# A change to a kernel

A Trainium2 kernel in raw Bass. Each change is traced through the code before it is run; then its result is given, and at the end why.

## The inputs

From the reference program:

~~~python
D_MODEL = 1024
BATCH = 1
SEQ = 1024
DEPTH = 1
DEC_BATCH = 1
DEC_SEQ = 32
PAST_LEN = 512
CHUNK = 64
N_META = 16
D_RG = 1024
N_RG_HEADS = 16
RG_HEAD_DIM = D_RG // N_RG_HEADS
RG_CONV = 4
RG_C = 8.0
D_CV = 1024
CV_CONV = 31
D_MIX = D_RG + D_CV
D_IN = 2 * D_RG + 3 * D_CV
EPS = 1e-6
kernel_name = 'hymba_rglru_conformer_stream_step'
_drawn_inputs = setup_inputs
def setup_inputs(seed: int = 0) -> dict:
    key = jax.random.key(seed)
    ks = jax.random.split(key, 24)
    f32 = jnp.float32
    nrm = lambda k, s, sc: jax.random.normal(k, s, f32) * sc
    u = jax.random.uniform(ks[12], (DEPTH, D_RG), f32, 0.9, 0.999)
    a0 = u ** (1.0 / RG_C)
    lam = jnp.log(a0) - jnp.log1p(-a0)
    return {
        'x_prompt': nrm(ks[0], (BATCH, SEQ, D_MODEL), 1.0),
        'x_sample': nrm(ks[1], (DEC_BATCH, DEC_SEQ, D_MODEL), 1.0),
        'state_rg_h': nrm(ks[2], (DEPTH, DEC_BATCH, D_RG), 0.5),
        'state_rg_conv': nrm(ks[3], (DEPTH, DEC_BATCH, RG_CONV - 1, D_RG), 1.0),
        'state_cv_conv': nrm(ks[4], (DEPTH, DEC_BATCH, CV_CONV - 1, D_CV), 0.5),
        'meta_tokens': nrm(ks[5], (N_META, D_MODEL), 1.0),
        'pre_norm_g': 1.0 + nrm(ks[6], (DEPTH, D_MODEL), 0.02),
        'w_in': nrm(ks[7], (DEPTH, D_MODEL, D_IN), D_MODEL ** -0.5),
        'rg_conv_w': nrm(ks[8], (DEPTH, RG_CONV, D_RG), RG_CONV ** -0.5),
        'rg_conv_b': nrm(ks[9], (DEPTH, D_RG), 0.02),
        'rg_wa': nrm(ks[10], (DEPTH, N_RG_HEADS, RG_HEAD_DIM, RG_HEAD_DIM), RG_HEAD_DIM ** -0.5),
        'rg_ba': nrm(ks[11], (DEPTH, D_RG), 0.02),
        'rg_wx': nrm(ks[13], (DEPTH, N_RG_HEADS, RG_HEAD_DIM, RG_HEAD_DIM), RG_HEAD_DIM ** -0.5),
        'rg_bx': nrm(ks[14], (DEPTH, D_RG), 0.02),
        'rg_lambda': lam,
        'cv_conv_w': nrm(ks[15], (DEPTH, CV_CONV, D_CV), CV_CONV ** -0.5),
        'cv_conv_b': nrm(ks[16], (DEPTH, D_CV), 0.02),
        'cv_ln_g': 1.0 + nrm(ks[17], (DEPTH, D_CV), 0.02),
        'cv_ln_b': nrm(ks[18], (DEPTH, D_CV), 0.02),
        'cv_w_pw2': nrm(ks[19], (DEPTH, D_CV, D_CV), D_CV ** -0.5),
        'cv_b_pw2': nrm(ks[20], (DEPTH, D_CV), 0.02),
        'w_out': nrm(ks[21], (DEPTH, D_MIX, D_MODEL), D_MIX ** -0.5),
        'post_norm_g': 1.0 + nrm(ks[22], (DEPTH, D_MODEL), 0.02),
    }
def setup_inputs(seed=0):
    import zlib
    import numpy as np
    out = dict(_drawn_inputs(seed))
    spreads = {}
    factors = {'rg_ba': 8.0,
     'rg_bx': 8.0,
     'cv_conv_b': 2.737,
     'cv_ln_g': 4.788,
     'cv_ln_b': 5.623,
     'cv_b_pw2': 3.459,
     'post_norm_g': 3.99}
    for name, (base, spread) in spreads.items():
        noise = np.random.default_rng([zlib.crc32(name.encode()), seed]).standard_normal(out[name].shape)
        drawn = base * np.exp(spread * noise) if base else spread * noise
        out[name] = __import__('jax').numpy.asarray(drawn.astype(out[name].dtype))
    for name, factor in factors.items():
        out[name] = (out[name] * factor).astype(out[name].dtype)
    return out
~~~

## The kernel

This version passes the check below. Parts that the changes do not touch are left out, as marked.

~~~python
from contextlib import ExitStack
import numpy as np
import concourse.bass as bass
from concourse import mybir
from concourse.alu_op_type import AluOpType as ALU
F32 = mybir.dt.float32
F32R = mybir.dt.float32r
ACT = mybir.ActivationFunctionType
P = 128
D = 1024
KT = D // P
META, SEQ, DEC = 16, 1024, 32
T = META + SEQ + DEC
TO = SEQ + DEC
EPS = 1e-6
XCH = [(0, 358), (358, 358), (716, 356)]
OCH = 352
assert sum(n for _, n in XCH) == T and 3 * OCH == TO
RW = 4
# ... lines 20 to 22 left out
R_CH = R_LEN // 3
# ... lines 24 to 26 left out
CW = 31
CPAD = CW - 1
V_SAMPLE_IN = CPAD + META + SEQ + CPAD
V_IN = V_SAMPLE_IN + DEC
C_LEN = SEQ + CPAD + DEC
C_SAMPLE = SEQ + CPAD
C_CH = C_LEN // 3
assert 3 * C_CH == C_LEN and META + C_LEN + CPAD == V_IN
P_CW, P_RW, P_RB, P_BA, P_BX, P_LAM, P_CB, P_LG, P_LB, P_B2, P_PG, P_H0, P_RS, P_CS = (
    0, 31, 35, 36, 37, 38, 39, 40, 41, 42, 43, 44, 45, 48)
PAR = P_CS + CPAD
Q_CW, Q_BA, Q_BX, Q_SP, Q_NSP = PAR, PAR + CW, PAR + CW + 1, PAR + CW + 2, PAR + CW + 3
PARQ = Q_NSP + 1
# ... lines 40 to 44 left out
ORDER = {s: i for i, s in enumerate(SECTIONS)}
# ... lines 46 to 55 stand in the diff
          w_in, rg_conv_w, rg_conv_b, rg_wa, rg_ba, rg_wx, rg_bx, rg_lambda, cv_conv_w, cv_conv_b,
# ... lines 57 to 59 left out
    def take(nbytes):
        at = top[0]
        top[0] = at + (nbytes + 31) // 32 * 32
        assert top[0] <= nc.sbuf_usable_end, (top[0], nc.sbuf_usable_end)
        return at
    def at(name, shape, dt, offset):
# ... lines 66 to 78 stand in the diff
    w_lo = new("w_lo", [2, KT, P], F32R)
    w2_at = take(2 * 4 * D)
    w2_hi = at("w2_hi", [KT, P], F32R, w2_at)
    w2_lo = at("w2_lo", [KT, P], F32R, w2_at + 4 * D)
    par = new("par", [KT, PARQ])
    ident = new("ident", [P])
    mean_w = new("mean_w", [P])
    eps_col = new("eps_col", [1])
    WHI = [w_hi[:, 0], w_hi[:, 1], w2_hi[:, :, :]]
    WLO = [w_lo[:, 0], w_lo[:, 1], w2_lo[:, :, :]]
# ... lines 89 to 100 left out
    g_bcast = put("g_bcast", [D])
# ... lines 102 to 124 left out
    tanh_g = put("tanh_g", [T])
    cv_in = put("cv_in", [2, V_IN])
    acc = put("acc", [C_LEN])
    csum = put("csum", [C_LEN])
# ... lines 129 to 140 stand in the diff
    put3, _ = phase(arena + 4 * KT * TO)
    o_t = put3("o_t", [KT, TO])
    ssq = put3("ssq", [TO])
    rs_o = put3("rs_o", [3, 9])
    x_res = at("x_res", [2, D], F32, wstage_at)
    y_out = at("y_out", [2, D], F32, w2_at)
    ps = nc.alloc_psum_tensor("ps", [P, 8, 512], F32)
# ... lines 148 to 150 left out
    with ctx:
        def sem(name):
            return ctx.enter_context(nc.semaphore(name))
        x_loaded = [sem(f"x_loaded{i}") for i in range(4)]
        g_loaded = sem("g_loaded")
# ... lines 156 to 164 left out
        x_lo = sem("x_lo")
        par_turned = sem("par_turned")
        par_ready = sem("par_ready")
        der = sem("der")
        der_exp = sem("der_exp")
        pads = sem("pads")
        w_loaded = [sem("w_loaded0"), sem("w_loaded1")]
        sp_steps = sem("sp_steps")
        w_his = sem("w_his")
        w_los = sem("w_los")
        proj = sem("proj")
        g_read = sem("g_read")
        v_copied = sem("v_copied")
        one_added = sem("one_added")
# ... lines 179 to 183 left out
        gates_read = sem("gates_read")
# ... lines 185 to 213 left out
        mean_done = sem("mean_done")
# ... lines 215 to 220 stand in the diff
        ln_silu = sem("ln_silu")
        v_hi = sem("v_hi")
        v_lo = [sem("v_lo0"), sem("v_lo1")]
# ... lines 224 to 230 left out
        yh = sem("yh")
        yl = sem("yl")
# ... lines 233 to 255 left out
        NX = len(x_tiles)
# ... lines 257 to 268 left out
        def _(sp):
            def load_x(t):
                for row, src, r0, n in x_tiles[t]:
                    if t >= 4:
                        sp.wait_ge(x_normed, t - 3)
                    sp.dma_start(x_in[row:row + n, t % 4, :], src[r0:r0 + n, :]).then_inc(x_loaded[t % 4], 16)
            def load_w(slot, src):
                sp.dma_start(wstage[:, slot], src).then_inc(w_loaded[slot], 16)
            def w_in_cols(s, c):
# ... lines 278 to 287 stand in the diff
                load_x(t)
            sp.wait_ge(w_los, 1)
            load_w(0, w_in_cols("x", 0))
            sp.wait_ge(w_los, 2)
            load_w(1, w_in_cols("v", 1))
            sp.wait_ge(w_los, 3)
# ... lines 294 to 323 left out
            sp.wait_ge(w_los, N_IN)
# ... lines 325 to 329 left out
            sp.wait_ge(sgc_out, 16 * KT)
            sp.wait_ge(ln_rstd, 1)
            for h in range(2):
                sp.dma_start(silu_l[:, h], silu_spill[h]).then_inc(silu_loaded[h], 16)
            sp.wait_ge(w_los, N_PW + 1)
            load_w(0, w_pw_v[:, :, 2 * P:3 * P])
            sp.wait_ge(w_los, N_PW + 2)
            load_w(1, w_pw_v[:, :, 3 * P:4 * P])
            with sp.Fori(0, 2) as p:
                for h in range(2):
                    sp.wait_ge(yc, p * 2 + h + 1)
                    after_reg_wait()
                    sp.dma_start(silu_l[:, h], silu_spill[bass.ds(p * 2 + h + 2, 1)])\
                        .then_inc(silu_loaded[h], 16)
                    sp.wait_ge(w_los, p * 2 + N_PW + 3 + h)
                    after_reg_wait()
                    load_w(h, w_pw_v[:, :, bass.ds(p * (2 * P) + (h + 4) * P, P)])
            sp.wait_ge(y_done, 2 * KT)
            sp.dma_start(yr_spill[KT - 1], y_rg[:, :]).then_inc(yr_out, 16)
            sp.wait_ge(yr_out, 16 * KT)
            sp.wait_ge(h_saved, 2 * KT)
            sp.dma_start(yr[:, :, :], yr_spill.rearrange("k p t -> p k t")).then_inc(yr_in, 16)
            for h in range(2):
                sp.wait_ge(yc, 4 + h + 1)
                sp.dma_start(silu_l[:, h], silu_spill[6 + h]).then_inc(silu_loaded[h], 16)
                sp.wait_ge(w_los, N_PW + 7 + h)
                load_w(h, w_out_v[:, (1 - h) * KT:(2 - h) * KT, 0:P])
            with sp.Fori(1, KT) as e:
                for h in range(2):
                    sp.wait_ge(w_los, N_OUT + 2 * e - 1 + h)
                    after_reg_wait()
                    load_w(h, w_out_v[:, (1 - h) * KT:(2 - h) * KT, bass.ds(e * P, P)])
            sp.wait_ge(w_los, N_OUT + 2 * KT)
            flat = [t for j in out_tiles for t in j]
            for n, (c0, rows) in enumerate(flat[:2]):
                sp.dma_start(x_res[0:rows, n], xp_v[c0:c0 + rows, :]).then_inc(xr_loaded[n], 16)
            for n, (c0, rows) in enumerate(flat):
                dst, r0 = (y_prompt[0], c0) if c0 < SEQ else (y_sample[0], 0)
                sp.wait_ge(y_ready, n + 1)
                sp.dma_start(dst[r0:r0 + rows, :], y_out[0:rows, n % 2]).then_inc(y_stored[n % 2], 16)
# ... lines 370 to 376 left out
        def _(pool):
# ... lines 378 to 392 left out
            TT = pool.tensor_tensor
            def take_wait():
                pool.sem_inc(pool_steps, 1)
            def w_lo_part(slot, stage, n):
                pool.wait_ge(w_his, n)
                TT(WLO[slot], wstage[:, stage], WHI[slot], ALU.subtract).then_inc(w_los, 1)
# ... lines 399 to 419 left out
            def tile(c, b, fst, second):
# ... lines 421 to 430 left out
                if not fst:
# ... lines 432 to 434 left out
                    else:
                        pool.wait_ge(csummed, c - 1)
                        take_wait()
                        TT(csum[:, :].rearrange("p (a n) -> p a n", a=1), csum[:, :].rearrange("p (a n) -> p a n", a=1),
                           conv_out[:, bass.ds(c, 1), :], ALU.add).then_inc(csummed, 1)
            w_lo_part(0, 0, 1)
            w_lo_part(1, 1, 2)
            w_lo_part(2, 0, 3)
            pool.wait_ge(par_turned, 1)
            pool.memset(rg_in[:, 0:RPAD], 0.0).then_inc(pads, 1)
            pool.memset(rg_in[:, R_SAMPLE_IN + DEC:R_IN + 1], 0.0).then_inc(pads, 1)
# ... lines 446 to 453 stand in the diff
            tile(2, 0, False, False)
            with pool.Fori(1, KT // 2 - 1) as i:
                tile(i * 2 + 1, 1, False, False)
                tile(i * 2 + 2, 0, False, False)
# ... lines 458 to 472 stand in the diff
                                (rg_c_s[0, 0], O_RS, RPAD), (cv_c_p[0, 0], O_CP, CPAD),
                                (cv_c_s[0, 0], O_CS, CPAD)):
                pool.dma_start(dst, state_rows[row:row + n, :]).then_inc(st_out, 16)
            pool.wait_ge(st_out, 16 * 6)
        @block.tensor
        def _(pe):
# ... lines 479 to 482 left out
            def chunk(s, j, bank=None):
                bank = (BANK[s] + j) % 8 if bank is None else bank
                c0, n = (META + j * OCH, OCH) if s in ("gr", "gc") else XCH[j]
                w = WSLOT[s]
                for k in range(KT):
                    mm = product(ps[:, bank, 0:n], WHI[w][:, k], WLO[w][:, k],
                                 act_hi[:, k, c0:c0 + n], act_lo[:, k, c0:c0 + n], k == 0, k == KT - 1)
                mm.then_inc(proj, 1)
# ... lines 491 to 500 stand in the diff
                for m, bank in enumerate(banks):
                    mm = product(ps[:, bank, 0:R_CH], gate_h[:, m], gate_l[:, m],
                                 rg_xh[:, j * R_CH:(j + 1) * R_CH], rg_xl[:, j * R_CH:(j + 1) * R_CH],
                                 True, True)
                    mm.then_inc(gates, 1)
            def tile(c, fst):
                d = c + 1
                pe.wait_ge(w_los, c * NS + 4)
                if fst:
# ... lines 510 to 517 stand in the diff
                    pe.wait_ge(v_copied, 3)
                else:
                    pe.wait_ge(gr_read, c)
                for j in range(3):
                    chunk("v", j)
# ... lines 523 to 539 left out
                chunk("gr", 2)
                pe.wait_ge(gates_read, 6 * c + 2)
                gate_chunk(1)
# ... lines 543 to 564 stand in the diff
            c = KT - 1
            pe.wait_ge(w_los, c * NS + 3)
            pe.wait_ge(gates_read, 6 * c)
            for j in range(3):
                chunk("x", j)
            pe.wait_ge(w_los, N_IN - 1)
# ... lines 571 to 575 left out
            for j in range(3):
                mm = pe.matmul(ps[:, 1 + j, 0:C_CH], mean_w[:, :], csum[:, j * C_CH:(j + 1) * C_CH],
                               start=True, stop=True)
            mm.then_inc(mean_done, 1)
            pe.wait_ge(w_los, N_IN)
# ... lines 581 to 591 stand in the diff
            pe.wait_ge(gr_read, c + 1)
            chunk("gr", 2, LAST_GR_BANK[2])
            pe.wait_ge(ln_rstd, 1)
            pe.wait_ge(rgxl, c + 1)
            pe.wait_ge(gwl, 2 * c + 2)
            gate_chunk(0, (4, 5))
            def pw_pair(p, fst):
                for h in range(2):
                    pe.wait_ge(w_los, p * 2 + N_PW + h + 1)
                    if fst:
                        pe.wait_ge(centred, KT)
                        if h == 1:
                            pe.wait_ge(gates_read, 6 * KT - 4)
                    else:
# ... lines 606 to 615 stand in the diff
                        pe.wait_ge(gr_read, KT - 1 + 3)
                        pe.wait_ge(gates_read, 6 * KT - 4 + 2 * h)
# ... lines 618 to 621 left out
            pe.wait_ge(gates_read, 6 * KT)
# ... lines 623 to 625 left out
            for k in range(KT):
# ... lines 627 to 633 stand in the diff
                return product(ps[:, j, 0:n], WHI[h][:, k], WLO[h][:, k],
                               hi[:, k, c0:c0 + n], lo[:, k, c0:c0 + n], start, stop)
            pe.wait_ge(yc, KT)
            for h in range(2):
                pe.wait_ge(w_los, N_OUT + 1 + h)
                for k in range(KT):
                    pe.wait_ge(yl, h * KT + k + 1)
                    for j in range(3):
                        mm = o_steps(h, k, j, h == 0 and k == 0, h == 1 and k == KT - 1)
                        if h == 1 and k == KT - 1:
                            mm.then_inc(oproj, 1)
                if h == 0:
                    mm.then_inc(half_done, 1)
            with pe.Fori(1, KT - 1) as e:
                for h in range(2):
                    pe.wait_ge(w_los, e * 2 + N_OUT + 1 + h)
                    for j in range(3):
                        if h == 0:
                            pe.wait_ge(o_sq, e * 3 - 2 + j)
                        for k in range(KT):
                            mm = o_steps(h, k, j, h == 0 and k == 0, h == 1 and k == KT - 1)
                        if h == 1:
                            mm.then_inc(oproj, 1)
                    if h == 0:
                        mm.then_inc(half_done, 1)
            e = KT - 1
            def turn_out(j):
                pe.wait_ge(o_ssq, 3 * e + j + 1)
                for i, (c0, rows) in enumerate(out_tiles[j]):
                    mm = pe.matmul(ps[0:rows, 3, i:i + 1], ssq[:, c0:c0 + rows], mean_w[:, 0:1],
                                   start=(i == 0), stop=True, skip_group_check=True)
                mm.then_inc(ss_done, 1)
                for i, (c0, rows) in enumerate(out_tiles[j]):
# ... lines 667 to 669 left out
                    for k in range(KT):
                        mm = pe.transpose(ps[0:rows, 4 + 2 * (n % 2) + k // 4, k % 4 * P:(k % 4 + 1) * P],
                                          o_t[:, k, c0:c0 + rows], ident[:, :])
                    mm.then_inc(o_turned, 1)
            pe.wait_ge(w_los, N_OUT + 2 * KT)
            for j in range(3):
                pe.wait_ge(o_sq, 3 * e - 2 + j)
                for h in range(2):
                    for k in range(KT):
                        mm = o_steps(h, k, j, h == 0 and k == 0, h == 1 and k == KT - 1)
                mm.then_inc(oproj, 1)
# ... lines 681 to 684 left out
        def _(act):
# ... lines 686 to 688 left out
            def w_hi_part(slot, stage):
                A(WHI[slot], wstage[:, stage], ACT.Copy).then_inc(w_his, 1)
            act.preload_act_table(ACT.Sqrt)
            act.wait_ge(consts, 6)
            def x_stats(t):
                rows = x_rows[t]
# ... lines 695 to 697 left out
                A(sq_junk[0:rows, :], x_in[0:rows, t % 4, :], ACT.Square,
                  accum_out=sums[0:rows, t:t + 1]).then_inc(x_ss, 1)
                act.wait_ge(x_ss, t + 1)
                A(sums[0:rows, t:t + 1], sums[0:rows, t:t + 1], ACT.Sqrt, scale=1.0 / D,
# ... lines 702 to 732 stand in the diff
                if not (isinstance(d, int) and d == 0):
                    act.wait_ge(glu_done, 2 * d)
                A(tanh_g[:, 0:716].rearrange("p (j n) -> p j n", j=2), ps[:, 4:6, 0:358], ACT.Tanh,
                  scale=0.5).then_inc(g_read, 1)
                act.wait_ge(proj, n + 3)
                A(tanh_g[:, 716:T], ps[:, 6, 0:356], ACT.Tanh, scale=0.5).then_inc(g_read, 1)
            def cv_setup(d, b, reuse):
                if reuse:
                    act.wait_ge(conv_done, d - 1)
                    act.wait_ge(cv_saved, 2 * d - 2)
                    take_wait()
                A(par_cv[:, b:b + 1, :], par[:, bass.ds(d, 1), :], ACT.Copy).then_inc(par_cv_set, 1)
                A(cv_in[:, b:b + 1, CPAD + META + SEQ:V_SAMPLE_IN],
                  par[:, bass.ds(d, 1), P_CS:P_CS + CPAD], ACT.Copy, scale=2.0).then_inc(cv_state_set, 1)
# ... lines 747 to 773 left out
            def rg_input(c, b, n, fst):
                act.wait_ge(proj, n + 2)
                A(rg_in[:, RPAD:RPAD + 716].rearrange("p (j n) -> p j n", j=2), ps[:, 6:8, 0:358],
                  ACT.Copy).then_inc(x_read, 1)
                act.wait_ge(proj, n + 3)
                A(rg_in[:, RPAD + 716:RPAD + META + SEQ], ps[:, 0, 0:324], ACT.Copy).then_inc(x_read, 1)
                A(rg_in[:, R_SAMPLE_IN:R_SAMPLE_IN + DEC], ps[:, 0, 324:356], ACT.Copy).then_inc(x_read, 1)
                act.wait_ge(st_read, c + 1)
                act.wait_ge(x_read, 3 * c + 3)
                if not fst:
                    act.wait_ge(ix_done, c)
                A(rg_x[:, :], rg_in[:, 0:R_LEN], ACT.Identity, scale=par_rg[:, b, P_RW:P_RW + 1],
                  bias=par_rg[:, b, P_RB:P_RB + 1]).then_inc(rtap0, 1)
            def rg_high(c):
                act.wait_ge(rtaps, 3 * c + 3)
                A(rg_xh[:, :], rg_x[:, :], ACT.Copy).then_inc(rgxh, 1)
            def silu_of_gc(c, n, fst):
                act.wait_ge(proj, n + 3)
                if not fst:
                    act.wait_ge(sgc_out, 16 * c)
                A(silu_gc[:, :].rearrange("p (j n) -> p j n", j=3), ps[:, 4:7, 0:OCH], ACT.Silu)\
                    .then_inc(gc_read, 1)
# ... lines 796 to 813 left out
            def tile(c, b, fst, last):
# ... lines 815 to 817 left out
                act.wait_ge(w_loaded[1], c * 32 + 48)
                w_hi_part(0, 1)
                cv_setup(c + 1, 1 - b, not fst)
                rg_setup(c, b, fst, not fst)
# ... lines 822 to 830 stand in the diff
                silu_of_gc(c, n + 9, fst)
                act.wait_ge(w_loaded[0], c * 48 + 96)
                w_hi_part(0, 0)
# ... lines 834 to 837 left out
                act.wait_ge(proj, n + 15)
                if not fst:
                    act.wait_ge(yr_out, 16 * c)
                act.wait_ge(w_loaded[1], c * 32 + 64)
                w_hi_part(1, 1)
                gates_chunk(c, b, 1)
                gates_chunk(c, b, 2, (5, 6))
# ... lines 845 to 854 stand in the diff
# ... lines 855 to 858 left out
# ... lines 859 to 868 stand in the diff
                act.wait_ge(proj, n + 7 + j)
                act.wait_ge(yr_out, 16 * c)
                A(y_rg[:, j * OCH:(j + 1) * OCH], ps[:, LAST_GR_BANK[j], 0:OCH], ACT.Silu)\
# ... lines 872 to 883 stand in the diff
            A(rstd_b[:, :], rstd_b[:, :], ACT.Exp, scale=-0.5).then_inc(ln_rstd, 1)
            act.preload_act_table(ACT.Silu)
# ... lines 886 to 906 stand in the diff
            def pw_weights(p):
                for h in range(2):
                    act.wait_ge(pw, p * 2 + h + 1)
                    act.wait_ge(w_loaded[h], p * 16 + 16 * ((3 if h == 0 else 2) * KT + 2))
                    w_hi_part(h, h)
# ... lines 912 to 920 left out
            for i in range(2):
                A(state_rows[0:NOUT, i * 512:(i + 1) * 512], ps[0:NOUT, 3 + 4 * i, :], ACT.Copy)\
                    .then_inc(st_rows, 1)
# ... lines 924 to 930 stand in the diff
            def o_chunk(e, j, fst, tokens=0):
                c0, n = YCH[j]
                act.wait_ge(oproj, e * 3 + j + 1)
                act.wait_ge(par_ready, 1)
                A(o_t[:, bass.ds(e, 1), c0:c0 + n], ps[:, j, 0:n], ACT.Copy,
                  scale=par[:, bass.ds(e, 1), P_PG:P_PG + 1].rearrange("p a n -> p (a n)"))\
# ... lines 937 to 958 left out
            for j in range(3):
                o_chunk(e, j, False, tokens=3 * j)
                act.wait_ge(ss_done, j + 1)
                for i, (c0, rows) in enumerate(out_tiles[j]):
                    A(rs_o[0:rows, 0, 3 * j + i:3 * j + i + 1], ps[0:rows, 3, i:i + 1], ACT.Sqrt,
                      bias=eps_col[0:rows, :]).then_inc(ss_root, 1)
        @block.vector
        def _(dve):
            STT, TT, TS = dve.scalar_tensor_tensor, dve.tensor_tensor, dve.tensor_scalar
            def w_lo_part(slot, stage, hi_count):
                dve.wait_ge(w_his, hi_count)
                TT(WLO[slot], wstage[:, stage], WHI[slot], ALU.subtract).then_inc(w_los, 1)
            def x_norm_part(t):
                rows = x_rows[t]
                dve.wait_ge(x_rt, t + 1)
                dve.reciprocal(sums[0:rows, t:t + 1], sums[0:rows, t:t + 1]).then_inc(x_rs, 1)
                dve.wait_ge(x_rs, t + 1)
                if t == 0:
                    dve.wait_ge(g_loaded, 16)
                if t >= 2:
                    dve.wait_ge(x_turned, t - 1)
                STT(out=x_norm[0:rows, t % 2, :], in0=x_in[0:rows, t % 4, :], scalar=sums[0:rows, t:t + 1],
# ... lines 981 to 996 stand in the diff
                ins.then_inc(der, 1)
                dve.wait_ge(der, step[0])
            dve.wait_ge(par_ready, 1)
            lam = par[:, :, P_LAM]
# ... lines 1001 to 1024 left out
            def tap(d, b, k):
                src, w = cv_in[:, b, META + k:META + k + C_LEN], par_cv[:, b, Q_CW + k:Q_CW + k + 1]
                if k > 0:
                    dve.wait_ge(taps, d * CPAD + k)
                if k == 0:
                    TS(acc[:, :], src, w, par_cv[:, b, P_CB:P_CB + 1], ALU.mult, ALU.add).then_inc(taps, 1)
                elif k < CPAD:
                    STT(out=acc[:, :], in0=src, scalar=w, in1=acc[:, :], op0=ALU.mult,
                        op1=ALU.add).then_inc(taps, 1)
                else:
                    STT(out=conv_out[:, bass.ds(d, 1), :].rearrange("p a n -> p (a n)"), in0=src, scalar=w,
                        in1=acc[:, :], op0=ALU.mult, op1=ALU.add).then_inc(conv_done, 1)
            def some_taps(d, b, first, end):
                for k in range(first, end):
                    tap(d, b, k)
# ... lines 1040 to 1057 left out
            def rtap(c, b, k):
                if k == 1:
                    dve.wait_ge(rtap0, c + 1)
                else:
                    dve.wait_ge(rtaps, 3 * c + k - 1)
                STT(out=rg_x[:, :], in0=rg_in[:, k:k + R_LEN], scalar=par_rg[:, b, P_RW + k:P_RW + k + 1],
                    in1=rg_x[:, :], op0=ALU.mult, op1=ALU.add).then_inc(rtaps, 1)
# ... lines 1065 to 1088 left out
            def q_part(c):
                dve.wait_ge(a2_done, c + 1)
                dve.wait_ge(ix_done, c + 1)
                STT(out=rc[:, :], in0=rc[:, :], scalar=1.0, in1=rb[:, :], op0=ALU.add,
                    op1=ALU.mult).then_inc(q_done, 1)
            def tile(c, b, fst, at):
                d, o = c + 1, 1 - b
                conv_start(d, o, False)
# ... lines 1097 to 1109 stand in the diff
                    if k == 26:
                        ix_part(c)
                    if k == 28:
# ... lines 1113 to 1119 stand in the diff
            with dve.Fori(1, KT // 2 - 1) as i:
# ... lines 1121 to 1134 left out
            dve.wait_ge(mean_done, 1)
# ... lines 1136 to 1161 stand in the diff
                    w_lo_part(h, h, p * 2 + N_PW + 3 + h)
# ... lines 1163 to 1168 left out
            with dve.Fori(1, KT // 2) as p:
# ... lines 1170 to 1176 stand in the diff
            def add_squares(e, j, fst):
                c0, n = YCH[j]
                dve.wait_ge(o_sq, e * 3 + j + 1)
                if fst:
                    dve.tensor_copy(ssq[:, c0:c0 + n], ps[:, 3, 0:n]).then_inc(o_ssq, 1)
# ... lines 1182 to 1232 left out
~~~

## The check

Each version is built for the chip and then run in the instruction-level simulator with its race detector on. The run must end, and the outputs must be finite and agree with the reference within bounds. A version can fail by a data race, a semaphore race, a deadlock, NaN or inf, wrong values, a read of memory that it has not written, or a refusal by the build. The simulator fills memory that was never written with NaN and refuses most reads of bytes that still belong to an earlier tile. The race detector takes semaphore waits and drains, with what follows from them, as order. Queue order serves between TensorE's matmuls and transposes, except in the row-tile case below; on another engine it does not order a compute instruction's write after an earlier compute instruction's read, whatever the distance. It also counts as data races, when nothing orders them, two engines on one PSUM bank and 32-partition quadrant, reads included; two matmuls from different row tiles of one tiling mode into one bank and quadrant; and two Pool instructions in which different Q7 cores both read or both write the same 16 partitions, the cores being counted from each operand's start partition. A wait on an engine's compute instruction covers its earlier compute instructions. Most reads of SBUF or PSUM bytes last written under another tensor's name are refused, padding included.

## Change 1, to the kernel above

~~~diff
--- before.py
+++ after.py
@@ -46,10 +46,14 @@
 WSLOT = {"g": 0, "v": 1, "x": 2, "gc": 0, "gr": 1}
 BANK = {"g": 4, "v": 0, "x": 6, "gc": 4, "gr": 1}
 GATE_R_BANK, GATE_I_BANK = 7, 0
+X_BANK = [0, 2, 6]
 LAST_GR_BANK = [7, 3, 7]
 N_IN = NS * KT
 N_PW = N_IN
 N_OUT = N_IN + KT
+SQ_TILES = [0, 1, 2, 3, 4, 6]
+LO_POOL = [1, 3, 6]
+LO_DVE = [0, 2, 4, 5, 7]
 DER_STEPS = 22
 YCH = [(0, 384), (384, 384), (768, 288)]
 def build(nc, x_prompt, x_sample, state_rg_h, state_rg_conv, state_cv_conv, meta_tokens, pre_norm_g,
@@ -66,13 +70,11 @@
         return nc.alloc_sbuf_tensor_at(name, [P] + shape, dt, offset=offset)
     def new(name, shape, dt=F32):
         return at(name, shape, dt, take(4 * int(np.prod(shape))))
-    act_hi_at = take(4 * KT * T)
-    act_hi = at("act_hi", [KT, T], F32R, act_hi_at)
-    y_cv = at("y_cv", [KT, T], F32, act_hi_at)
+    act_hi = new("act_hi", [KT, T], F32R)
     act_lo = new("act_lo", [KT, T], F32R)
     conv_at = take(4 * KT * C_LEN)
     conv_out = at("conv_out", [KT, C_LEN], F32, conv_at)
-    cv_hi = at("cv_hi", [KT, C_LEN], F32R, conv_at)
+    yc_lo = at("yc_lo", [KT, C_LEN], F32R, conv_at)
     wstage_at = take(2 * 4 * D)
     wstage = at("wstage", [2, KT, P], F32, wstage_at)
     w_hi = new("w_hi", [2, KT, P], F32R)
@@ -129,12 +131,11 @@
     assert 4 * D <= 4 * R_LEN
     par_rows = at("par_rows", [D], F32, arena)
     put2, spot2 = phase(cv_bufs)
-    sqs = put2("sqs", [2, C_LEN])
+    sqs = put2("sqs", [4, C_LEN])
+    rstd_at = spot2[0]
     rstd_b = put2("rstd_b", [C_LEN])
-    silu_v_at = spot2[0]
-    silu_v = put2("silu_v", [2, C_LEN])
     silu_l = at("silu_l", [2, TO], F32, cv_bufs)
-    state_rows = at("state_rows", [D], F32, silu_v_at)
+    state_rows = at("state_rows", [D], F32, rstd_at)
     assert arena + 4 * KT * TO <= cv_bufs
     yr = at("yr", [KT, TO], F32, arena)
     yr_lo = at("yr_lo", [KT, TO], F32R, arena)
@@ -215,6 +216,7 @@
         centred = sem("centred")
         squared = sem("squared")
         sq_used = sem("sq_used")
+        sq_paired = sem("sq_paired")
         var_done = sem("var_done")
         ln_rstd = sem("ln_rstd")
         z_done = sem("z_done")
@@ -278,10 +280,10 @@
                 return w_in_v[:, :, bass.ds(c * P + COLUMN[s] * D, P)]
             def after_reg_wait():
                 sp.sem_inc(sp_steps, 1)
-            for t in range(3):
+            load_x(0)
+            sp.dma_start(g_bcast[:, :], pre_norm_g.broadcast_to([P, D])).then_inc(g_loaded, 16)
+            for t in range(1, 4):
                 load_x(t)
-            sp.dma_start(g_bcast[:, :], pre_norm_g.broadcast_to([P, D])).then_inc(g_loaded, 16)
-            load_x(3)
             load_w(0, w_in_cols("g", 0))
             load_w(1, w_in_cols("v", 0))
             for t in range(4, NX):
@@ -446,8 +448,8 @@
             pool.memset(cv_in[:, :, 0:CPAD], 0.0).then_inc(pads, 1)
             pool.wait_ge(pads, 3)
             add_one(0)
+            w_lo_part(0, 0, 4)
             conv_input(0, 0)
-            w_lo_part(0, 0, 4)
             w_lo_part(1, 1, 5)
             tile(0, 0, True, False)
             tile(1, 1, False, True)
@@ -458,15 +460,13 @@
             rg_low(KT - 1)
             y_part(KT - 2, KT - 1)
             w_lo_part(0, 0, N_PW + 1)
-            pool.wait_ge(proj, 3 * N_IN)
-            for c in range(0, KT, 2):
-                if c == 4:
-                    w_lo_part(1, 1, N_PW + 2)
-                pool.wait_ge(v_hi, 2 * c + 2)
-                TT(act_lo[:, c, 0:SEQ], silu_v[:, c % 2, 0:SEQ], cv_hi[:, c, 0:SEQ],
+            for i, k in enumerate(LO_POOL):
+                pool.wait_ge(v_hi, 2 * k + 2)
+                TT(act_lo[:, k, 0:SEQ], conv_out[:, k, 0:SEQ], act_hi[:, k, 0:SEQ],
                    ALU.subtract).then_inc(v_lo[0], 1)
-                TT(act_lo[:, c, SEQ:TO], silu_v[:, c % 2, C_SAMPLE:C_LEN], cv_hi[:, c, SEQ:TO],
+                TT(act_lo[:, k, SEQ:TO], conv_out[:, k, C_SAMPLE:C_LEN], act_hi[:, k, SEQ:TO],
                    ALU.subtract).then_inc(v_lo[0], 1)
+            w_lo_part(1, 1, N_PW + 2)
             y_part(KT - 1, KT - 1 + 3)
             pool.wait_ge(st_rows, 2)
             for dst, row, n in ((rg_h_p[0], O_HP, 1), (rg_h_s[0], O_HS, 1), (rg_c_p[0, 0], O_RP, RPAD),
@@ -491,10 +491,10 @@
             def turn_x(t):
                 rows = x_rows[t]
                 pe.wait_ge(x_normed, t + 1)
-                if t >= 2:
-                    pe.wait_ge(x_lo, t - 1)
+                if t >= 3:
+                    pe.wait_ge(x_lo, t - 2)
                 for k in range(KT):
-                    mm = pe.transpose(ps[:, 2 * (t % 2) + k // 4, k % 4 * P:k % 4 * P + rows],
+                    mm = pe.transpose(ps[:, X_BANK[t % 3] + k // 4, k % 4 * P:k % 4 * P + rows],
                                       x_norm[0:rows, t % 2, k * P:(k + 1) * P], ident[0:rows, 0:rows])
                 mm.then_inc(x_turned, 1)
             def gate_chunk(j, banks=(GATE_R_BANK, GATE_I_BANK)):
@@ -510,8 +510,9 @@
                     pe.wait_ge(g_read, 2)
                 else:
                     pe.wait_ge(gc_read, c)
-                    pe.wait_ge(gates_read, 6 * c)
                 for j in range(3):
+                    if j == 1 and not fst:
+                        pe.wait_ge(gates_read, 6 * c)
                     chunk("g", j)
                 pe.wait_ge(w_los, c * NS + 5)
                 if fst:
@@ -543,22 +544,21 @@
                 pe.wait_ge(gc_read, c + 1)
                 gate_chunk(2, (5, 6))
             pe.wait_ge(consts, 6)
-            for t in range(NX):
-                turn_x(t)
-                if t % 3 == 2:
-                    pe.wait_ge(w_los, 1)
-                    pe.wait_ge(x_lo, t + 1)
-                    chunk("g", t // 3)
+            for j, (t0, t1) in enumerate(((0, 5), (5, 8), (8, NX))):
+                for t in range(t0, t1):
+                    turn_x(t)
+                pe.wait_ge(w_los, 1)
+                pe.wait_ge(x_lo, 3 * j + 3)
+                chunk("g", j)
             pe.wait_ge(par_loaded, 16 * len(par_src))
-            pe.wait_ge(x_lo, NX)
             for k in range(KT):
-                mm = pe.transpose(ps[:, 2 + k // 4, k % 4 * P:k % 4 * P + PAR],
+                mm = pe.transpose(ps[:, 3 + 4 * (k // 4), k % 4 * P:k % 4 * P + PAR],
                                   par_rows[0:PAR, k * P:(k + 1) * P], ident[0:PAR, 0:PAR])
             mm.then_inc(par_turned, 1)
-            pe.wait_ge(par_ready, 1)
             pe.wait_ge(w_los, 2)
             for j in range(3):
                 chunk("v", j)
+            pe.wait_ge(par_ready, 1)
             tile(0, True)
             with pe.Fori(1, KT - 1) as c:
                 tile(c, False)
@@ -581,11 +581,14 @@
             pe.wait_ge(x_read, 3 * c + 3)
             chunk("gr", 0, LAST_GR_BANK[0])
             pe.wait_ge(gc_read, KT)
-            for k in range(KT):
-                pe.wait_ge(squared, k + 1)
+            for k in SQ_TILES:
+                if k < 4:
+                    pe.wait_ge(squared, k + 1)
+                else:
+                    pe.wait_ge(sq_paired, k // 2 - 1)
                 for j in range(3):
-                    mm = pe.matmul(ps[:, 4 + j, 0:C_CH], mean_w[:, :], sqs[:, k % 2, j * C_CH:(j + 1) * C_CH],
-                                   start=(k == 0), stop=(k == KT - 1))
+                    mm = pe.matmul(ps[:, 4 + j, 0:C_CH], mean_w[:, :], sqs[:, k % 4, j * C_CH:(j + 1) * C_CH],
+                                   start=(k == 0), stop=(k == SQ_TILES[-1]))
                 mm.then_inc(sq_used, 1)
             pe.wait_ge(centred, KT)
             chunk("gr", 1, LAST_GR_BANK[1])
@@ -606,10 +609,13 @@
                         pe.wait_ge(yc, p * 2 + h - 1)
                     for k in range(KT):
                         if fst:
-                            pe.wait_ge(v_lo[k % 2], k // 2 * 2 + 2)
+                            if k in LO_POOL:
+                                pe.wait_ge(v_lo[0], 2 * LO_POOL.index(k) + 2)
+                            else:
+                                pe.wait_ge(v_lo[1], 2 * LO_DVE.index(k) + 2)
                         for j in range(3):
                             mm = product(ps[:, 4 * h + j, 0:OCH], WHI[h][:, k], WLO[h][:, k],
-                                         cv_hi[:, k, j * OCH:(j + 1) * OCH],
+                                         act_hi[:, k, j * OCH:(j + 1) * OCH],
                                          act_lo[:, k, j * OCH:(j + 1) * OCH], k == 0, k == KT - 1)
                     mm.then_inc(pw, 1)
                     if fst:
@@ -627,7 +633,7 @@
                 mm = pe.transpose(ps[0:NOUT, 3 + 4 * (k // 4), k % 4 * P:(k % 4 + 1) * P],
                                   states[:, k, :], ident[:, :])
             mm.then_inc(st_turned, 1)
-            halves = [(cv_hi, act_hi), (act_lo, yr_lo)]
+            halves = [(act_hi, yc_lo), (act_lo, yr_lo)]
             def o_steps(h, k, j, start, stop):
                 hi, lo = halves[h]
                 c0, n = YCH[j]
@@ -702,31 +708,29 @@
                   bias=eps_col[0:rows, :]).then_inc(x_rt, 1)
             def x_hi_part(t):
                 rows = x_rows[t]
-                b = 2 * (t % 2)
+                b = X_BANK[t % 3]
                 act.wait_ge(x_turned, t + 1)
                 A(act_hi[:, :, t * P:t * P + rows].rearrange("p (b k) t -> p b k t", b=2),
                   ps[:, b:b + 2, :].rearrange("p b (k t) -> p b k t", t=P)[:, :, :, 0:rows],
                   ACT.Copy).then_inc(x_hi, 1)
-            for t in range(NX + 1):
+            for t in range(NX + 2):
                 if t < NX:
                     x_stats(t)
+                if t >= 2:
+                    x_hi_part(t - 2)
                 if t == 2:
                     act.wait_ge(w_loaded[0], 16)
                     w_hi_part(0, 0)
-                if t >= 1:
-                    x_hi_part(t - 1)
             act.wait_ge(w_loaded[1], 16)
             w_hi_part(1, 1)
             act.wait_ge(w_loaded[0], 32)
             w_hi_part(2, 0)
             act.wait_ge(par_turned, 1)
             A(par[:, :, 0:PAR].rearrange("p (b k) n -> p b k n", b=2),
-              ps[:, 2:4, :].rearrange("p b (k n) -> p b k n", n=P)[:, :, :, 0:PAR],
+              ps[:, 3:8:4, :].rearrange("p b (k n) -> p b k n", n=P)[:, :, :, 0:PAR],
               ACT.Copy).then_inc(par_ready, 1)
             act.wait_ge(der, 2)
             A(small[:, 1, :], small[:, 1, :], ACT.Exp, scale=-1.0).then_inc(der_exp, 1)
-            act.wait_ge(pads, 3)
-            act.wait_ge(der, DER_STEPS)
             def gate_tanh(d):
                 n = 0 if isinstance(d, int) and d == 0 else d * (3 * NS) - 9
                 act.wait_ge(proj, n + 2)
@@ -822,9 +826,9 @@
                 copy_v(c + 1, 1 - b)
                 act.wait_ge(w_loaded[0], c * 48 + 64)
                 w_hi_part(1, 0)
+                rg_input(c, b, n + 6, fst)
                 if not fst:
                     root(c - 1)
-                rg_input(c, b, n + 6, fst)
                 act.wait_ge(w_loaded[0], c * 48 + 80)
                 w_hi_part(2, 0)
                 rg_high(c)
@@ -845,10 +849,12 @@
                 A(y_rg[:, :].rearrange("p (j n) -> p j n", j=3), ps[:, 1:4, 0:OCH], ACT.Silu)\
                     .then_inc(gr_read, 1)
                 decay(c, b, fst)
-            cv_setup(0, 0, False)
             gate_tanh(0)
             act.wait_ge(w_loaded[0], 48)
             w_hi_part(0, 0)
+            act.wait_ge(pads, 3)
+            act.wait_ge(der, DER_STEPS)
+            cv_setup(0, 0, False)
             copy_v(0, 0)
             act.wait_ge(w_loaded[1], 32)
             w_hi_part(1, 1)
@@ -859,10 +865,11 @@
             c = KT - 1
             n = c * (3 * NS) + 6
             rg_setup(c, 1, False, True)
+            rg_input(c, 1, n, False)
+            silu_of_gc(c, n + 3, False)
+            rg_high(c)
             root(c - 1)
-            rg_input(c, 1, n, False)
-            rg_high(c)
-            silu_of_gc(c, n + 3, False)
+            act.preload_act_table(ACT.Silu)
             act.wait_ge(w_loaded[0], 16 * (3 * KT + 1))
             w_hi_part(0, 0)
             def last_silu(j):
@@ -872,12 +879,12 @@
                     .then_inc(gr_read, 1)
             for k in range(KT):
                 act.wait_ge(centred, k + 1)
-                if k >= 2:
-                    act.wait_ge(sq_used, k - 1)
-                A(sqs[:, k % 2, :], conv_out[:, k, :], ACT.Square).then_inc(squared, 1)
+                if k >= 4:
+                    act.wait_ge(sq_used, k - 3)
+                A(sqs[:, k % 4, :], conv_out[:, k, :], ACT.Square).then_inc(squared, 1)
                 if k == 1:
                     last_silu(0)
-            act.wait_ge(sq_used, KT)
+            act.wait_ge(sq_used, len(SQ_TILES))
             A(rstd_b[:, :].rearrange("p (j n) -> p j n", j=3), ps[:, 4:7, 0:C_CH], ACT.Ln,
               bias=eps_col[:, :]).then_inc(ln_rstd, 1)
             act.wait_ge(ln_rstd, 1)
@@ -886,21 +893,19 @@
             for k in range(KT + 1):
                 if k < KT:
                     act.wait_ge(z_done, k + 1)
-                    if k >= 2:
-                        act.wait_ge(v_lo[k % 2], k // 2 * 2)
-                    A(silu_v[:, k % 2, :], conv_out[:, k, :], ACT.Silu, scale=par[:, k, P_LG:P_LG + 1],
+                    A(conv_out[:, k, :], conv_out[:, k, :], ACT.Silu, scale=par[:, k, P_LG:P_LG + 1],
                       bias=par[:, k, P_LB:P_LB + 1]).then_inc(ln_silu, 1)
+                if k == 0:
+                    last_silu(1)
+                    last_silu(2)
+                    act.wait_ge(proj, 3 * N_IN)
                 if k >= 1:
                     act.wait_ge(ln_silu, k)
-                    A(cv_hi[:, k - 1, 0:SEQ], silu_v[:, (k - 1) % 2, 0:SEQ], ACT.Copy).then_inc(v_hi, 1)
-                    A(cv_hi[:, k - 1, SEQ:TO], silu_v[:, (k - 1) % 2, C_SAMPLE:C_LEN], ACT.Copy)\
+                    A(act_hi[:, k - 1, 0:SEQ], conv_out[:, k - 1, 0:SEQ], ACT.Copy).then_inc(v_hi, 1)
+                    A(act_hi[:, k - 1, SEQ:TO], conv_out[:, k - 1, C_SAMPLE:C_LEN], ACT.Copy)\
                         .then_inc(v_hi, 1)
-                if k == 2:
-                    last_silu(1)
-                if k == 4:
-                    last_silu(2)
-                    act.wait_ge(w_loaded[1], 16 * (2 * KT + 1))
-                    w_hi_part(1, 1)
+            act.wait_ge(w_loaded[1], 16 * (2 * KT + 1))
+            w_hi_part(1, 1)
             act.wait_ge(h_done, 2 * c)
             act.wait_ge(b_done, c)
             gates_chunk(c, 1, 0, (4, 5))
@@ -924,7 +929,7 @@
             act.wait_ge(pw, KT)
             for k in range(KT):
                 act.wait_ge(yc, k + 1)
-                A(cv_hi[:, k, 0:TO], y_cv[:, k, 0:TO], ACT.Copy).then_inc(yh, 1)
+                A(act_hi[:, k, 0:TO], conv_out[:, k, 0:TO], ACT.Copy).then_inc(yh, 1)
             act.wait_ge(yr_in, 16)
             for k in range(KT):
                 A(act_lo[:, k, 0:TO], yr[:, k, :], ACT.Copy).then_inc(yh, 1)
@@ -981,16 +986,16 @@
                     in1=g_bcast[0:rows, :], op0=ALU.mult, op1=ALU.mult).then_inc(x_normed, 1)
             def x_lo_part(t):
                 rows = x_rows[t]
-                b = 2 * (t % 2)
+                b = X_BANK[t % 3]
                 dve.wait_ge(x_hi, t + 1)
                 src = ps[:, b:b + 2, :].rearrange("p b (k t) -> p (b k) t", t=P)[:, :, 0:rows]
                 TT(act_lo[:, :, t * P:t * P + rows], src, act_hi[:, :, t * P:t * P + rows],
                    ALU.subtract).then_inc(x_lo, 1)
-            for t in range(NX + 1):
+            for t in range(NX + 2):
                 if t < NX:
                     x_norm_part(t)
-                if t >= 1:
-                    x_lo_part(t - 1)
+                if t >= 2:
+                    x_lo_part(t - 2)
             step = [0]
             def chain(ins):
                 step[0] += 1
@@ -1097,13 +1102,13 @@
                 gate_low(c)
                 tap(d, o, 3)
                 for k in range(4, CW):
-                    if not fst and k == 4:
+                    if not fst and k == at + 3:
                         b_part(c - 1)
-                    if not fst and k == 5:
+                    if not fst and k == at + 4:
                         scan(c - 1, 1 - b)
-                    if not fst and k == 6:
+                    if not fst and k == at + 5:
                         save_h(c - 1)
-                    if at <= k < at + 3:
+                    if not fst and at <= k < at + 3:
                         rtap(c, b, k - at + 1)
                     if k == at + 3:
                         save_rg(c)
@@ -1113,7 +1118,11 @@
                         q_part(c)
                     tap(d, o, k)
             conv_start(0, 0, True)
-            some_taps(0, 0, 3, CW)
+            some_taps(0, 0, 3, 26)
+            for k in range(1, RW):
+                rtap(0, 0, k)
+                tap(0, 0, 25 + k)
+            some_taps(0, 0, 29, CW)
             tile(0, 0, True, 4)
             tile(1, 1, False, 6)
             tile(2, 0, False, 7)
@@ -1136,26 +1145,27 @@
             for k in range(KT):
                 t = conv_out[:, k, :].rearrange("p (j n) -> p j n", j=3)
                 TT(t, t, ps[:, 1:4, 0:C_CH], ALU.subtract).then_inc(centred, 1)
+            for i, k in enumerate((4, 6)):
+                dve.wait_ge(squared, k + 2)
+                TT(sqs[:, k % 4, :], sqs[:, k % 4, :], sqs[:, k % 4 + 1, :], ALU.add).then_inc(sq_paired, 1)
             dve.wait_ge(ln_rstd, 2)
             def ln_lo(k):
                 dve.wait_ge(v_hi, 2 * k + 2)
-                dve.wait_ge(proj, 3 * N_IN)
-                TT(act_lo[:, k, 0:SEQ], silu_v[:, k % 2, 0:SEQ], cv_hi[:, k, 0:SEQ],
+                TT(act_lo[:, k, 0:SEQ], conv_out[:, k, 0:SEQ], act_hi[:, k, 0:SEQ],
                    ALU.subtract).then_inc(v_lo[1], 1)
-                TT(act_lo[:, k, SEQ:TO], silu_v[:, k % 2, C_SAMPLE:C_LEN], cv_hi[:, k, SEQ:TO],
+                TT(act_lo[:, k, SEQ:TO], conv_out[:, k, C_SAMPLE:C_LEN], act_hi[:, k, SEQ:TO],
                    ALU.subtract).then_inc(v_lo[1], 1)
-            for k in range(KT + 2):
+            for k in range(KT + 3):
                 if k < KT:
-                    dve.wait_ge(squared, k + 1)
                     TT(conv_out[:, k, :], conv_out[:, k, :], rstd_b[:, :], ALU.mult).then_inc(z_done, 1)
-                if k >= 2 and k % 2:
-                    ln_lo(k - 2)
+                if k - 3 in LO_DVE:
+                    ln_lo(k - 3)
             def pw_out(p):
                 for h in range(2):
                     k = p * 2 + h
                     dve.wait_ge(pw, k + 1)
                     dve.wait_ge(silu_loaded[h], p * 16 + 16)
-                    STT(out=y_cv[:, bass.ds(k, 1), 0:TO].rearrange("p a (j n) -> p (a j) n", j=3),
+                    STT(out=conv_out[:, bass.ds(k, 1), 0:TO].rearrange("p a (j n) -> p (a j) n", j=3),
                         in0=ps[:, 4 * h:4 * h + 3, 0:OCH], scalar=par[:, bass.ds(k, 1), P_B2:P_B2 + 1].rearrange("p a n -> p (a n)"),
                         in1=silu_l[:, h].rearrange("p (j n) -> p j n", j=3), op0=ALU.add,
                         op1=ALU.mult).then_inc(yc, 1)
@@ -1170,7 +1180,7 @@
                 pw_out(p)
             for k in range(KT):
                 dve.wait_ge(yh, k + 1)
-                TT(act_hi[:, k, 0:TO], y_cv[:, k, 0:TO], cv_hi[:, k, 0:TO], ALU.subtract).then_inc(yl, 1)
+                TT(yc_lo[:, k, 0:TO], conv_out[:, k, 0:TO], act_hi[:, k, 0:TO], ALU.subtract).then_inc(yl, 1)
             for k in range(KT):
                 dve.wait_ge(yh, KT + k + 1)
                 TT(yr_lo[:, k, :], yr[:, k, :], act_lo[:, k, 0:TO], ALU.subtract).then_inc(yl, 1)
~~~

### Trace

1. The diff, hunk by hunk.
 - Constants `X_BANK`, `SQ_TILES`, `LO_POOL`, `LO_DVE`.
 - SBUF: `act_hi` loses its alias `y_cv`; `cv_hi` becomes `yc_lo` (F32R) over `conv_out`. `sqs` grows from 2 to 4 slots, `silu_v` goes, `state_rows` moves to `rstd_at`.
 - New semaphore `sq_paired`.
 - SP: order of the first x loads.
 - Pool: `w_lo_part(0,0,4)` before `conv_input`; low parts for tiles 1, 3, 6.
 - PE: x transposes over three bank pairs, `gates_read` wait moved, par transposes to banks 3 and 7, six variance matmuls, `v_lo` waits, `act_hi` as the pw operand, `halves`.
 - ACT: x loop lag 2, `par` read `ps[:, 3:8:4]`, moved waits, in-place Silu, `last_silu` moved, final splits.
 - DVE: x loop lag 2, tap order, pair sums, `ln_lo`, `y_cv` to `conv_out`, `yc_lo`.

2. x pipeline. T = 1072, so NX is 9 if tiles hold 128 rows (8·128 = 1024, rest 48). PE `turn_x(t)` uses banks 0-1, 2-3, 6-7 and waits `x_lo >= t-2` for t>=3, so tile t-3 has been read by DVE, which itself waited `x_hi >= t-2`. Both readers finish before the overwrite. x_norm has two slots: DVE waits `x_turned >= t-1` before slot t%2, closing reuse. x_in slot t%4 is reloaded after `x_normed >= t-3`; that also follows the ACT read through x_rt.

3. Does the lag of 2 deadlock? ACT at t does `x_stats(t)` then `x_hi_part(t-2)`. DVE `x_norm_part(t)` needs `x_turned >= t-1`, i.e. tile t-2 transposed, which needs `x_lo >= t-4`, tile t-5 lowered, done in DVE iteration t-3. It closes. PE chunk g0 after turning tiles 0..4 waits `x_lo >= 3`: DVE lowers tile 2 in iteration 4 after norm(4), which needs x_turned 3. `w_los >= 1` needs Pool's part after ACT's `w_hi_part(0,0)` at t == 2, whose load follows x loads 0-3. The load of tile 4 onwards sits behind w loads 0 and 1, not blocked. Then tiles 5-7 and `x_lo >= 6`; DVE iteration 7 lowers tile 5 after norm(7), needing x_turned 6, which PE gives. Then tile 8, `x_lo >= 9`.

4. Chunk columns: chunk 0 covers 0..358, tiles 0-2 end at 384. Chunk 1 ends 716, tiles 0-5 end 768. Chunk 2 needs all. Banks 4, 5, 6 for g: chunk 2 writes bank 6, which x tiles 2, 5, 8 use (6-7). After `x_lo >= 9` bank 6 is free. Chunk 0 in bank 4 and chunk 1 in bank 5 touch no x bank. Good.

5. par transposes. They write banks 3 and 7: bank 3 was last read for tile 7, bank 7 for tile 8, both before x_lo 9, which PE awaited. The ACT read `ps[:, 3:8:4]` gives banks 3 and 7, arranged b=2, k=4, matching `3 + 4*(k//4)`. Matmuls of v now run before `par_ready`, in banks 0, 1, 2; ACT reads 3 and 7. Bank 0 and 1's last x tile is 6, bank 2's is 7. All are past. tile(0, True) writes x into 6, 7, 0 after `par_ready`, closing bank 7. par_rows at arena is not moved.

6. `gates_read` wait before j == 1 of g. In tile c, chunk "g" 0 writes bank 4 before `gates_read >= 6c`. Banks 5 and 6 hold gate_chunk(2, (5, 6)), so only j = 1, 2 conflict. Bank 4 was gc's, awaited by `gc_read >= c`. The v chunks at banks 0, 1, 2 come after and are covered: chunk g 1 waits 6c. Closed.

7. Pool `w_lo_part(0,0,4)` before `conv_input(0,0)`. It needs w_his 4: ACT's third part, then `gate_tanh(0)`, load at 48, `w_hi_part(0,0)`. On ACT, `gate_tanh(0)` now precedes the wait on `pads` and `der`. gate_tanh waits proj 2 and 3. WHI[0] overwritten after proj 3 for g: fine. tanh_g aliases something in the arena? `par_rows` sits at `arena`; tanh_g's address is among omitted lines. gate_tanh(0) comes after ACT's `par_turned` wait, so the PE reads of par_rows are finished. x_in, x_norm or g_bcast under tanh_g: reads by DVE end with x_normed, PE x_turned, and ACT saw `par_turned`, which follows x_lo 9 on PE, after all DVE norms. Closed. The `small`/`der` scratch is used by DVE until DER_STEPS; before, ACT waited on it before tanh. Whether `small` overlaps tanh_g lies in left-out lines; it is not visible.

8. Does Pool's reorder cycle? Pool's `pads` and `add_one(0)` come first; add_one needs g_read 2 from gate_tanh, which needs PE proj 3 only. ACT then waits `pads` 3, issued by Pool before add_one. Fine. `w_his` 4 comes from ACT before `pads`. Closed.

9. cv_setup(0,0) comes after der; par_cv reads Q columns that der made. copy_v follows. Pool conv_input presumably waits v_copied. Closed.

10. DVE taps. Taps 3..25, then rtap(0,0,1) with tap 26, rtap 2 with tap 27, rtap 3 with 28, then 29 and 30. Count is 31. rtap 1 waits `rtap0 >= 1`, which needs ACT `rg_input(0,...)` in tile(0): proj for x of tile 0, so PE tile(0, True) x part. Do ACT operations before it need DVE's conv of tile 0 to end? ACT tile(0): cv_setup(1, 1, reuse False), gate_tanh(1) at d=1 waits `glu_done >= 2`, Pool's conv_input. copy_v(1), rg_input with fst. Pool's tile(0) follows conv_input(0,0). PE: `tile(0)` does g of tile 1 and v of tile 1 and `v_copied >= 3` before x. copy_v(1, 1) writes buffer 1 of cv_in or a staging area; the other slot is free of DVE. Pool tile(0,0,True) has add_one and conv_input(1,...) possibly. None of the printed waits needs conv_done 1. Closed on the printed lines.

11. tile(0, 0, True, 4) then skips rtap through `not fst`, with save_rg at k == 7; gate_low(0) is placed after conv_start as before, and ACT rg_high waits `rtaps >= 3c+3`. rtaps reach 3 earlier. For later tiles b_part(c-1) now falls at at+3. rtap writes rg_x for c: does b_part or scan of c-1 read rg_x or rb? ACT's rg_x write waits `ix_done >= c`, which is tile c-1's ix_part, so rg_x is free. b_part needs root(c-1), which ACT now issues after rg_input. ACT rg_input waits `ix_done >= c`, issued by DVE in tile c-1 at k == 26. rtap 1 waits rtap0 c+1 then. DVE's b_part follows rtaps; ACT root follows rg_input. rg_high then waits rtaps: after root, and root needs q_done of c-1, done. No cycle. at = 7: b_part at 10, scan 11, save_h 12, save_rg also at 10; rtap at 7, 8, 9.

12. Last tile c = 7 on ACT: rg_input, silu_of_gc, rg_high, root(6). rg_high waits rtaps 24, whose DVE code is in left-out lines. If DVE's epilogue ran b_part(6), needing root(6), before rtap(7), then ACT would wait on rtaps and DVE on root: those lines (1121-1134) are left out and unchanged by the diff. In the old ACT order root preceded rg_input, so either order on DVE would have passed there. This is a real question; the printed lines do not settle it.

13. Is there other evidence? The old loop did rtap at k in at..at+2 with b_part at k == 4; tile at 6 or 7 means b_part came before rtap, and the change moved it because root moved behind rg_input. root still precedes rg_high there, so order within tiles is safe either way. In the epilogue the rg_high comes before root, an order the author chose with DVE's left-out lines unaltered.

14. Variance. ACT squares tile k into slot k%4 after `sq_used >= k-3` for k>=4: k=7 needs sq_used 4, PE's matmul of tile 3. PE order 0, 1, 2, 3, 4, 6 gives sq_used 1..6. DVE pairs: k=4 waits squared 6, slot 0 += slot 1; k=6 waits squared 8, slot 2 += slot 3. PE k=4 waits `sq_paired >= 1`, k=6 waits 2. Start at k==0, stop at 6. ACT waits sq_used 6. PE reads fp32 sqs; sum covers all eight tiles. The old z wait on `squared` is gone, but ln_rstd 2 follows all squares on ACT. last_silu(0) at k==1 waits `proj`; PE issues that chunk earlier, before the squares.

15. PE `chunk("gr", 1)` uses bank 3 after centred; chunk 2 waits `gr_read >= c+1` for bank 7; ACT's last_silu(0) gives c+1. `gate_chunk(0,(4,5))` waits `ln_rstd` 1. ACT last_silu(1), (2) now after Silu k=0, waiting proj from PE, which needs no v_hi. Then `proj 3*N_IN`, all projections read act_hi before v_hi writes: closed for ACT; Pool and DVE act_lo writes follow v_hi.

16. In-place Silu on conv_out: DVE mult of k precedes (z_done); the copy waits ln_silu. Low parts read conv_out under its own name. DVE lags: LO_DVE 7 at k=10, the last trip. v_lo[0] counts 2,4,6; v_lo[1] 2..10, with index maths matching. Pool's `w_lo_part(1,1,N_PW+2)` waits ACT's part after the loop; fine. Pool's v_hi wait follows proj.

17. pw_out writes conv_out tile k after `pw >= k+1`. Low parts read conv_out tile k before v_lo, awaited by PE before pw: ordered. ACT copies to act_hi after `pw >= KT`. yc_lo at conv_at: DVE writes yc_lo tile k in place from conv_out tile k, stride C_LEN; the read is under conv_out just written, and ACT's read is awaited through `yh`. halves match. The states transposes and cv states do not use conv_out.

18. Space: sqs +2·4·C_LEN minus silu_v 2·4·C_LEN cancels; same total. `state_rows` over rstd_b: 4 KiB in 4·1086; DVE's rstd_b reads end by z_done 8, which ACT awaited. silu_l (2·1056) at cv_bufs overlies sqs, loaded after `ln_rstd >= 1`, which follows sq_used 6. The waits stand on SP. But ACT's Squares and DVE pairs precede sq_used. Closed.

19. Weighing: all data and bank questions close; the riskiest access is `yc_lo` over `conv_out`, closed by `dve.wait_ge(yh, k + 1)`. The remaining doubt is the ACT order `rg_high` before `root(c - 1)` against the left-out DVE epilogue, which the printed lines do not show failing. The forecast is a pass, with a hang as the next possibility.

Verdict before the run: it passes the check (chance of passing: 74 in 100).

### Result

The version failed with a semaphore race.

~~~text
SemaphoreRace: DVE (I-4736) increments semaphore 124:w_los from 42 to 43 and is not ordered after SP (I-264)'s wait for it >= 42, which can be met by Pool (I-660) (incremented it to 42) and also by this update: on hardware the wait may pass after either.
~~~

## Trying a fix

SP waits `w_los >= N_PW + 2`, 42, before reloading `wstage` slot 1. Pool makes count 42; DVE makes 43 in `pw_out(0)`, after ACT's 43rd high part, which waits `pw >= 1`. Before the change Pool's `w_lo_part(1, 1, N_PW + 2)` stood at `c == 4`, ahead of low parts that PE awaited for that first `pw`. The change moved it behind all of `LO_POOL`. PE's `h == 0` pass asks only for `w_los >= 41` and `v_lo`, so `pw` 1, ACT's part and DVE's update can all precede Pool's. Step 16 looked only at the ACT side of this move. A repair must put Pool's update before `pw` 1. A PE wait for 42 supplies it and leaves Pool's new order alone.

~~~diff
--- before.py
+++ after.py
@@ -604,4 +604,5 @@
                     if fst:
                         pe.wait_ge(centred, KT)
+                        pe.wait_ge(w_los, N_PW + 2)
                         if h == 1:
                             pe.wait_ge(gates_read, 6 * KT - 4)
~~~

Pool's 42 now precedes PE's first `pw`, then ACT's 43rd high part, then DVE's 43, so the update follows the one SP counted. ACT's part 42 follows its Silu loop and needs no `pw`; Pool needs only `v_hi` and that part, so the wait should not form a cycle. The slot 1 load for it is likely among left-out SP lines. A second fault hidden by this one is the main risk. Chance of passing: 82 in 100.

The patched version passed the check.

The run confirms that ordering Pool's part before PE's first `pw` removes the race; the patched version was not run on a chip. The patch cures the fault but orders more than it needs: ACT's part 42 stands after its whole Silu loop and Pool's part 42 after its low parts, so no product of PE's `h == 0` pass can start before these end, where before the pass waited tile by tile on `v_lo`. "must put Pool's update before `pw` 1" is too strong: a DVE wait for `w_los` 42 before its first part would serve. "asks only for `w_los >= 41` and `v_lo`" omits `centred`. The slot 1 load was a guess at left-out lines.

## Why change 1 failed

For a wait for at least a count, an increment that the wait did not count is safe when it is ordered after the wait, or after the increments that the wait counted. Before the change, Pool's program order into `v_lo[0]` for tiles 4 and 6 gave the second order.

The printed code gives no other order, so a chip could be harmed: SP may overwrite `wstage[:, 1]` while Pool reads it, and PE's `h == 1` wait may release it onto an unfinished `WLO[1]`. A slow Pool would be needed; not run.

The trace in hindsight. Step 16 went wrong: "Pool's `w_lo_part(1,1,N_PW+2)` waits ACT's part after the loop; fine." It checked that the call could proceed, but did not list who else increments `w_los` or what orders them. The removed `if c == 4:` lines and DVE's `w_lo_part(h, h, p * 2 + N_PW + 3 + h)` were both printed, so this was visible before the run.

Step 17 checked `pw` order for the data in `conv_out` but not for the semaphore. Step 1's list of the Pool changes leaves this move out, and step 19's "all data and bank questions close" was too wide: the reuse of `wstage[:, 1]` and the read of `WLO[1]` rest on `w_los` 42.

Steps 12 and 19 kept a hang as the alternative, from `rg_high` before `root(c - 1)`. The patched version leaves that order as it was, and it passed.

To carry over. When a change moves an increment on a semaphore that two engines raise, list each later increment and trace whether its chain of waits still includes the moved one, or else the wait that counts it; either order is enough. An unrelated count, here `v_lo`, may have carried that order.
